# A change to a kernel

A Trainium2 kernel in Tile. Each change is traced through the code before it is run; then its result is given, and at the end why.

## The inputs

From the reference program:

~~~python
D_MODEL = 1024
BATCH = 1
SEQ = 2048
DEPTH = 1
DEC_BATCH = 8
DEC_SEQ = 4
PAST_LEN = 512
PAGE_SIZE = 128
MIX_WIDTH = D_MODEL
DIFF_WIDTH = MIX_WIDTH // 2
RET_WIDTH = MIX_WIDTH - DIFF_WIDTH
DIFF_V_DIM = 128
N_DIFF_HEADS = DIFF_WIDTH // DIFF_V_DIM
DIFF_QK_DIM = DIFF_V_DIM // 2
ROT_DIM = DIFF_QK_DIM // 4
ROPE_THETA = 500000.0
RET_V_DIM = 128
N_RET_HEADS = RET_WIDTH // RET_V_DIM
RET_QK_DIM = RET_V_DIM // 2
RET_THETA = 10000.0
RET_CHUNK = 128
Q_BLOCK = 128
D_FF = -(-8 * D_MODEL // (3 * 256)) * 256
NORM_EPS = 1e-6
SUBLN_EPS = 1e-5
SPLIT_SIZES = (
    N_DIFF_HEADS * 2 * DIFF_QK_DIM,
    N_DIFF_HEADS * 2 * DIFF_QK_DIM,
    N_DIFF_HEADS * DIFF_V_DIM,
    N_RET_HEADS * RET_QK_DIM,
    N_RET_HEADS * RET_QK_DIM,
    N_RET_HEADS * RET_V_DIM,
    RET_WIDTH,
)
IN_WIDTH = sum(SPLIT_SIZES)
SPLIT_POINTS = tuple(int(s) for s in np.cumsum(SPLIT_SIZES)[:-1])
kernel_name = 'hymba_diffattn_retnet_step'
_drawn_inputs = setup_inputs
def setup_inputs(seed: int = 0) -> dict:
    key = jax.random.key(seed)
    ks = jax.random.split(key, 16)
    n_pages = PAST_LEN // PAGE_SIZE
    n_used = DEC_BATCH * n_pages
    n_phys = n_used + max(1, n_used // 4)
    def normal(k, shape, scale):
        return jax.random.normal(k, shape, jnp.float32) * scale
    page_table = jax.random.permutation(ks[0], n_phys)[:n_used].reshape(DEC_BATCH, n_pages).astype(jnp.int32)
    return {
        'x_prompt': normal(ks[1], (BATCH, SEQ, D_MODEL), 1.0),
        'x_sample': normal(ks[2], (DEC_BATCH, DEC_SEQ, D_MODEL), 1.0),
        'cache_diff_k': normal(ks[3], (DEPTH, n_phys, PAGE_SIZE, N_DIFF_HEADS, 2, DIFF_QK_DIM), 1.0),
        'cache_diff_v': normal(ks[4], (DEPTH, n_phys, PAGE_SIZE, N_DIFF_HEADS, DIFF_V_DIM), 1.0),
        'state_ret': normal(ks[5], (DEPTH, DEC_BATCH, N_RET_HEADS, RET_QK_DIM, RET_V_DIM), 0.5),
        'page_table': page_table,
        'norm_mix_g': 1.0 + normal(ks[6], (DEPTH, D_MODEL), 0.02),
        'w_in': normal(ks[7], (DEPTH, D_MODEL, IN_WIDTH), D_MODEL ** -0.5),
        'diff_lambda': normal(ks[8], (DEPTH, 4, DIFF_QK_DIM), 0.1),
        'diff_subln_g': 1.0 + normal(ks[9], (DEPTH, DIFF_V_DIM), 0.02),
        'w_out': normal(ks[10], (DEPTH, MIX_WIDTH, D_MODEL), MIX_WIDTH ** -0.5),
        'norm_ffn_g': 1.0 + normal(ks[11], (DEPTH, D_MODEL), 0.02),
        'w_ffn_in': normal(ks[12], (DEPTH, D_MODEL, 2 * D_FF), D_MODEL ** -0.5),
        'w_ffn_out': normal(ks[13], (DEPTH, D_FF, D_MODEL), D_FF ** -0.5),
        'norm_final_g': 1.0 + normal(ks[14], (D_MODEL,), 0.02),
    }
def setup_inputs(seed=0):
    import zlib
    import numpy as np
    out = dict(_drawn_inputs(seed))
    spreads = {}
    factors = {'diff_subln_g': 4.954, 'norm_ffn_g': 4.475, 'norm_final_g': 2.864}
    for name, (base, spread) in spreads.items():
        noise = np.random.default_rng([zlib.crc32(name.encode()), seed]).standard_normal(out[name].shape)
        drawn = base * np.exp(spread * noise) if base else spread * noise
        out[name] = __import__('jax').numpy.asarray(drawn.astype(out[name].dtype))
    for name, factor in factors.items():
        out[name] = (out[name] * factor).astype(out[name].dtype)
    return out
~~~

## The kernel

This version passes the check below. Parts that the changes do not touch are left out, as marked.

~~~python
import math
from contextlib import ExitStack
from itertools import chain
import numpy as np
import concourse.bacc as bacc
import concourse.bass as bass
import concourse.tile as tile
from concourse import mybir
from concourse.bass_utils import run_bass_kernel_spmd
F32 = mybir.dt.float32
F32R = mybir.dt.float32r
BF16 = mybir.dt.bfloat16
# ... lines 13 to 15 left out
AX = mybir.AxisListType
PSUM = bass.MemoryType.PSUM
DRAM = bass.MemoryType.DRAM
P = 128
S = 2048
DB = 8
DT = 4
NS = DB * DT
T = S + NS
D = 1024
KT = D // P
NQ = S // P
NH = 4
DFF = 2816
NF = DFF // P
PAST = 512
NPG = PAST // P
EPS = 1e-6
SUB_EPS = 1e-5
LAM_INIT = 0.8 - 0.6 * math.exp(-0.3 * 0)
QK_SCALE = 0.125
def bc(ap, axis, shape):
    return ap.unsqueeze(axis).broadcast_to(shape)
class Step:
    def __init__(self, nc, tc, a):
        self.nc, self.tc, self.a = nc, tc, a
    def run(self):
        tc = self.tc
        with (
            tc.tile_pool(name="dram", bufs=1, space=DRAM) as dram,
            tc.tile_pool(name="const", bufs=1) as const,
        ):
            self.qk_d = [dram.tile([2, NH, 2, 2, 64, 512], F32R, name=f"qk_d{g}") for g in range(4)]
            self.cat_d = dram.tile([T, D], F32, name="cat_d")
            self.v_d = dram.tile([S, NH * P], F32, name="v_d")
            self.x2_d = dram.tile([T, D], F32, name="x2_d")
# ... lines 52 to 61 stand in the diff
            self.gate_s = kp.tile([NS, 512], F32, name="gate_s")
            self.rv_s = kp.tile([NS, 512], F32, name="rv_s")
            self.projection()
            self.mixer(keep)
            self.ffn()
    def constants(self, pool):
        nc, a = self.nc, self.a
        def load(name, shape, dt=F32):
            t = pool.tile(shape, dt, name=name)
            nc.gpsimd.dma_start(t, a[name])
            return t
        self.ident = load("ident", [P, P])
        self.identb = load("identb", [P, P], BF16)
# ... lines 75 to 92 stand in the diff
    def rsqrt_mean(self, out, ss, n, eps, eng=None):
        nc = self.nc
        w = out.shape[-1]
        (eng or nc.vector).tensor_scalar(out, ss, 1.0 / n, eps, ALU.mult, ALU.add)
        nc.gpsimd.tensor_tensor(out, out, self.half[: out.shape[0], :w], ALU.pow)
    def split(self, hi, lo, src):
        nc = self.nc
        nc.scalar.copy(hi, src)
        nc.vector.tensor_tensor(lo, src, hi.bitcast(F32), ALU.subtract)
    def rope(self, out, x, t, m, off, width, units):
        nc, rp = self.nc, self.rope_t
        hw = width // 2
        tmp = self.rows.tile([P, units, width], F32, tag="rtmp", name="rtmp", bufs=1)
        cos = rp[:m, t, off : off + width]
        sin = rp[:m, t, off + width : off + 2 * width]
        nc.vector.tensor_tensor(
            tmp[:m, :, :hw], x[:, :, hw:width], bc(sin[:, :hw], 1, [m, units, hw]), ALU.mult
        )
        nc.vector.tensor_tensor(
            tmp[:m, :, hw:], x[:, :, :hw], bc(sin[:, hw:], 1, [m, units, hw]), ALU.mult
        )
        nc.vector.tensor_tensor(
            out[:, :, :width], x[:, :, :width], bc(cos, 1, [m, units, width]), ALU.mult
        )
        nc.vector.tensor_tensor(out[:, :, :width], out[:, :, :width], tmp[:m], ALU.add)
    def projection(self):
        nc, tc, a = self.nc, self.tc, self.a
        order = (1, 2, 0, 3, 5, 4)
        with (
            tc.tile_pool(reuse_waits="tile", name="pa", bufs=1) as pa,
            tc.tile_pool(reuse_waits="tile", name="px", bufs=1) as px,
            tc.tile_pool(reuse_waits="tile", name="pw", bufs=1) as pw,
            tc.tile_pool(reuse_waits="tile", name="rows", bufs=2) as rows,
            tc.tile_pool(reuse_waits="tile", name="early", bufs=2, side="right") as early,
            tc.tile_pool(reuse_waits="tile", name="ps", bufs=1, space=PSUM) as ps,
        ):
            self.rows, self.ps, self.early = rows, ps, early
# ... lines 130 to 138 left out
            for g in range(4):
                tiles = [4 * g + i for i in range(4)] + ([NQ] if g == 0 else [])
# ... lines 141 to 149 left out
                for kp in range(KT // 2):
# ... lines 151 to 154 left out
                    for j in range(2):
                        gk = gmix[:, 2 * kp + j : 2 * kp + j + 1]
                        nc.scalar.activation(h[:, j], xr[:, j], AF.Copy, scale=gk)
                        nc.vector.scalar_tensor_tensor(
                            l[:, j], xr[:, j], gk, h[:, j].bitcast(F32), ALU.mult, ALU.subtract
                        )
                    xh.append(h)
                    xl.append(l)
                    load_w(order[0], kp)
                if g == 0:
# ... lines 165 to 167 left out
                    nc.vector.tensor_tensor(xsr, xsr, bc(gmix, 2, [P, KT, NS]), ALU.mult)
# ... lines 169 to 172 left out
                for i, t in enumerate(tiles):
# ... lines 174 to 179 left out
                n = len(tiles)
                self.rsqrt_mean(rstd[:, :n], ss[:, :n], D, EPS)
                nc.vector.tensor_scalar(rstd8[:, :n], rstd[:, :n], QK_SCALE, None, ALU.mult)
                rqk, gate = {}, {}
                for bi, b in enumerate(order):
# ... lines 185 to 187 left out
                    for i, t in enumerate(tiles):
                        m = NS if t == NQ else P
                        z = ps.tile([P, 512], F32, tag="z", name="z", bufs=3)
# ... lines 191 to 228 left out
    def fold(self, pool, z, n):
# ... lines 230 to 232 left out
        nc.vector.tensor_tensor(zs, z[:NS, :n], zs, ALU.add)
        return zs
    def put_qk(self, b, t, m, z, scale):
        nc, a, rows, ps = self.nc, self.a, self.rows, self.ps
# ... lines 237 to 243 left out
        tp = ps.tile([P, NH, P], F32, tag="tp", name="tp", bufs=2)
# ... lines 245 to 255 left out
        if j == 3:
            for sp, src in ((0, self.qk_hi), (1, self.qk_lo)):
                for mp in range(2):
                    nc.gpsimd.dma_start(
                        self.qk_d[t // 4][b, :, mp, sp].rearrange("h d t -> d h t"),
                        src[64 * mp : 64 * mp + 64],
                    )
    def rope_in_place(self, x, t, m):
# ... lines 264 to 266 left out
        nc.vector.tensor_tensor(tmp[:m, :, :8], x[:, :, 8:16], bc(sin[:, :8], 1, [m, 8, 8]), ALU.mult)
        nc.vector.tensor_tensor(tmp[:m, :, 8:], x[:, :, :8], bc(sin[:, 8:], 1, [m, 8, 8]), ALU.mult)
        nc.vector.tensor_tensor(x[:, :, :16], x[:, :, :16], bc(cos, 1, [m, 8, 16]), ALU.mult)
        nc.vector.tensor_tensor(x[:, :, :16], x[:, :, :16], tmp[:m], ALU.add)
    def put_v(self, t, m, z, scale):
        nc, a = self.nc, self.a
        if t == NQ:
            nc.scalar.activation(self.vs, z[:m], AF.Copy, scale=scale)
            nc.sync.dma_start(a["v_sample"], self.vs)
# ... lines 276 to 280 left out
    def gated_out(self, m, o, gt, dst):
# ... lines 282 to 287 left out
        cat = rows.tile([P, 512], F32, tag="rcat", name="rcat", bufs=2)
        for h in range(NH):
            c = slice(P * h, P * h + P)
            nc.vector.scalar_tensor_tensor(
                cat[:m, c], o[:m, h, :], ss[:m, h : h + 1], gt[:m, c], ALU.mult, ALU.mult
            )
        nc.sync.dma_start(dst, cat[:m])
    def retention(self, t, rot, gt, rv):
        nc, a, rows, ps = self.nc, self.a, self.rows, self.ps
        flat = rot.rearrange("p u d -> p (u d)")
        tp = ps.tile([P, 4, P], F32, tag="tp", name="tp", bufs=2)
# ... lines 299 to 302 left out
        sm = rows.tile([P, NH, P], F32, tag="sm", name="sm", bufs=2)
        ops = []
        for e in range(2):
            r = slice(64 * e, 64 * e + 64)
            sp = ps.tile([P, 2, P], F32, tag="r", name="sp", bufs=3)
            for j in range(2):
                nc.tensor.matmul(sp[:, j, :], rt[r, 2 + j, :], rt[r, j, :], start=True, stop=True)
            nc.vector.tensor_tensor(sm[:, e::2, :], sp, self.rmask[:, e::2, :], ALU.mult)
        for e in range(2):
            r = slice(64 * e, 64 * e + 64)
            op = ps.tile([P, 2, P], F32, tag="r", name="op", bufs=3)
            for j in range(2):
                h = 2 * j + e
                nc.tensor.matmul(
                    op[:, j, :], sm[:, h, :], rv[:, P * h : P * h + P], start=True, stop=self.state is None
# ... lines 318 to 320 left out
            ops.append(op)
        kd = rows.tile([P, NH, 64], F32, tag="kd", name="kd", bufs=2)
        nc.vector.tensor_tensor(kd, rot[:, 4:, :], bc(self.rdec[:, 4:8], 2, [P, NH, 64]), ALU.mult)
        up = ps.tile([P, 2, P], F32, tag="r", name="up", bufs=3)
# ... lines 325 to 327 left out
        st = rows.tile([P, 2, P], F32, tag="state", name="state", bufs=2)
        for j in range(2):
            if self.state is None:
                nc.vector.tensor_copy(st[:, j, :], up[:, j, :])
            else:
                nc.vector.scalar_tensor_tensor(
                    st[:, j, :], self.state[:, j, :], self.rdec[:, 8 + j : 9 + j], up[:, j, :], ALU.mult, ALU.add
                )
        self.state = st
        if t == NQ - 1:
            nc.sync.dma_start(a["ret_prompt"].rearrange("(j p) e -> p j e", p=P), st)
        o = rows.tile([P, NH, P], F32, tag="ro", name="ro", bufs=2)
        for e in range(2):
            nc.vector.tensor_tensor(
                o[:, e::2, :], ops[e], bc(self.rdec[:, e:4:2], 2, [P, 2, P]), ALU.mult
            )
        self.gated_out(P, o, gt, self.cat_d[P * t : P * t + P, 512:])
    def sample_retention(self, pool, ps):
# ... lines 346 to 362 left out
        tp = ps.tile([P, 8, NS], F32, tag="t", name="stp")
# ... lines 364 to 368 left out
        sp = ps.tile([NS, NH, NS], F32, tag="t", name="ssp")
        for h in range(NH):
            nc.tensor.matmul(sp[:, h, :], rt[:64, 4 + h, :], rt[:64, h, :], start=True, stop=True)
        sm = pool.tile([NS, NH, NS], F32, name="ssm")
        nc.vector.tensor_tensor(sm, sp, smask, ALU.mult)
        qm = pool.tile([P, NH, 4, NS], F32, name="sqm")
        for h in range(NH):
            nc.vector.tensor_tensor(qm[:, h], bm, bc(rt[:, h, :], 1, [P, 4, NS]), ALU.mult)
        yield -1.7
        op = ps.tile([NS, NH, P], F32, tag="z", name="sop")
        for h in range(NH):
            nc.tensor.matmul(op[:, h, :], sm[:, h, :], rv[:m, P * h : P * h + P], start=True, stop=False)
# ... lines 381 to 384 left out
        nc.vector.tensor_tensor(o[:m], op, bc(sdec[:, 0:4], 2, [m, NH, P]), ALU.mult)
# ... lines 386 to 388 left out
        nc.vector.tensor_tensor(
# ... lines 390 to 392 left out
            ALU.mult,
        )
        for j in range(4):
            km = pool.tile([NS, NH, 2, 64], F32, tag="skm", name="skm", bufs=1)
            for c in range(2):
                nc.vector.tensor_scalar(
                    km[:, :, c, :], kd[:, :, c, :], bmr[:, 2 * j + c : 2 * j + c + 1], None, ALU.mult
                )
            up = ps.tile([P, NH, P], F32, tag="z", name="sup")
# ... lines 402 to 409 left out
            for h in range(NH):
                nc.vector.scalar_tensor_tensor(
                    sr[:, j, h, :], sr[:, j, h, :], float(self.gamma[h] ** DT), up[:, h, :], ALU.mult, ALU.add
# ... lines 413 to 415 left out
    def decode(self, dc, ps):
        nc, a = self.nc, self.a
        pt = dc.tile([P, DB * NPG], I32, name="pt")
        nc.sync.dma_start(pt, a["pages"].partition_broadcast(P))
# ... lines 420 to 423 left out
        nc.vector.tensor_scalar(ptf, ptf, float(P), piota, ALU.mult, ALU.add)
# ... lines 425 to 433 left out
        nc.vector.scalar_tensor_tensor(coef, dsel[:, 1:2], self.neglam, dsel[:, 0:1], ALU.mult, ALU.add)
# ... lines 435 to 452 left out
        for half in range(2):
            bs = slice(4 * half, 4 * half + 4)
            sn = ps.tile([P, 512], F32, tag="t", name="dsn")
# ... lines 456 to 463 left out
            sm = dc.tile([P, NS], F32, tag="dsm", name="dsm", bufs=1)
            nc.vector.tensor_tensor(sm, sn[:, :NS], dmask[:, half, :], ALU.add)
            sp = ps.tile([P, NPG, P], F32, tag="z", name="dsp")
# ... lines 467 to 478 left out
            mx = dc.tile([P, 2], F32, tag="dmx", name="dmx", bufs=1)
            nc.vector.tensor_reduce(mx[:, 0:1], sp, AX.XY, ALU.max, negate=True)
            nc.vector.tensor_reduce(mx[:, 1:2], sm, AX.X, ALU.max, negate=True)
            yield -0.1
            mn = dc.tile([P, 1], F32, tag="dmn", name="dmn", bufs=1)
            nc.vector.tensor_tensor(mn, mx[:, 0:1], mx[:, 1:2], ALU.min)
            pr = dc.tile([P, PAST + NS], F32, tag="dpr", name="dpr", bufs=1)
            sums = dc.tile([P, 2], F32, tag="dsum", name="dsum", bufs=1)
            nc.scalar.activation(
                pr[:, :PAST], sp.rearrange("p g t -> p (g t)"), AF.Exp, bias=mn, accum_out=sums[:, 0:1]
            )
            nc.scalar.activation(pr[:, PAST:], sm, AF.Exp, bias=mn, accum_out=sums[:, 1:2])
            yield -0.1
            k = dc.tile([P, 1], F32, tag="dk", name="dk", bufs=1)
            nc.vector.tensor_tensor(k, sums[:, 0:1], sums[:, 1:2], ALU.add)
            nc.vector.reciprocal(k, k)
            nc.vector.tensor_tensor(k, k, coef, ALU.mult)
            nc.vector.tensor_scalar(pr, pr, k, None, ALU.mult)
            yield -0.1
            at = dc.tile([P, NPG, P], F32, tag="dat", name="dat", bufs=1)
            atn = dc.tile([NS, P], F32, tag="datn", name="datn", bufs=1)
            tp = ps.tile([P, NPG, P], F32, tag="t", name="dtp")
            for j in range(NPG):
                nc.tensor.matmul(tp[:, j, :], pr[:, P * j : P * j + P], comb, start=True, stop=True)
            tn = ps.tile([NS, P], F32, tag="t", name="dtn")
            nc.tensor.matmul(tn, pr[:, PAST:], comb, start=True, stop=True)
            nc.scalar.copy(at, tp)
            nc.vector.tensor_copy(atn, tn)
            yield -0.1
            op = ps.tile([P, NH, P], F32, tag="z", name="dop")
            nc.tensor.matmul(op.rearrange("p h e -> p (h e)"), atn, self.vs, start=True, stop=False)
            for i in range(4):
                r = slice(32 * i, 32 * i + 32)
                for j in range(NPG):
                    vg = page("vcache", 4 * half + i, j)
                    nc.tensor.matmul(
                        op[r].rearrange("p h e -> p (h e)"), at[:, j, r], vg, start=False, stop=j == NPG - 1
                    )
                    yield 0.87
            od = dc.tile([P, P], F32, tag="dod", name="dod", bufs=1)
            nc.vector.tensor_scalar(od, op[:, 0, :], dsel[:, 2:3], None, ALU.mult)
            for h in range(1, NH):
                nc.vector.scalar_tensor_tensor(od, op[:, h, :], dsel[:, 2 + h : 3 + h], od, ALU.mult, ALU.add)
            ss = dc.tile([P, 1], F32, tag="dss", name="dss", bufs=1)
            junk = dc.tile([P, P], F32, tag="djunk", name="djunk", bufs=1)
            nc.scalar.activation(junk, od, AF.Square, accum_out=ss)
            yield -0.1
            self.rsqrt_mean(ss, ss, P, SUB_EPS, nc.gpsimd)
            yield -0.1
            oc = dc.tile([P, P], F32, tag="doc", name="doc", bufs=2)
            nc.vector.scalar_tensor_tensor(oc, od, ss, self.gsub, ALU.mult, ALU.mult)
            for i in range(4):
                t0 = S + DT * (4 * half + i)
                for h in range(NH):
                    nc.sync.dma_start(
                        self.cat_d[t0 : t0 + DT, P * h : P * h + P],
                        oc[32 * i + DT * h : 32 * i + DT * h + DT, :],
                    )
            yield -0.1
# ... lines 538 to 628 stand in the diff
        self.parts += [(st, 0, cut)] + ([(st, cut, nb)] if cut < nb else [])
    def flush(self):
# ... lines 631 to 645 stand in the diff
        nch = (nk + 1023) // 1024
        mx = aw.tile([P, 2], F32, tag="mx", name="mx", bufs=4)
        chunks = []
        for c in range(nch):
            w = min(1024, nk - 1024 * c)
            sp = ps.tile([P, 1024], F32, tag="s", name="sp", bufs=2)
            for o in range(0, w, 512):
                n = min(512, w - o)
                nn = 256 if n == 128 else n
                k = ks[2 * c + o // 512][:, mp, :nn]
                last = c == nch - 1 and o + 512 >= w
                nc.tensor.matmul(sp[:, o : o + nn], q[:, 2 * mp, sl], k, start=True, stop=False)
                if last:
                    nc.tensor.matmul(sp[:, w - P : w], self.identb, self.maskb, start=False, stop=False)
                nc.tensor.matmul(sp[:, o : o + nn], q[:, 2 * mp + 1, sl], k, start=False, stop=True)
            nc.vector.tensor_reduce(mx[:, c : c + 1], sp[:, :w], AX.X, ALU.max, negate=True)
            chunks.append((sp, w))
        mn = mx[:, 0:1]
        if nch > 1:
            mn = aw.tile([P, 1], F32, tag="mn", name="mn", bufs=4)
            nc.vector.tensor_tensor(mn, mx[:, 0:1], mx[:, 1:2], ALU.min)
        st["mx"] = (chunks, mn)
    def exps(self, st, mp):
        nc, aw = self.nc, self.aw
        chunks, mn = st["mx"]
        ptiles = []
        for c, (sp, w) in enumerate(chunks):
            p = aw.tile([P, 1024], F32, tag=f"p{mp}", name=f"p{mp}", bufs=(5, 3)[mp])
            nc.scalar.activation(
                p[:, :w], sp[:, :w], AF.Exp, bias=mn, accum_out=st["sum"][:, 2 * c + mp : 2 * c + mp + 1]
            )
            ptiles.append((p, w))
        st["p"].append(ptiles)
    def combine(self, st):
        nc, aw = self.nc, self.aw
        nk = P * (st["i"] + 1)
        s4 = st["sum"]
        sm = s4[:, 0:2]
        if nk > 1024:
            nc.vector.tensor_tensor(sm, sm, s4[:, 2:4], ALU.add)
        r = aw.tile([P, 2], F32, tag="rs", name="rs", bufs=3)
        nc.vector.reciprocal(r, sm)
        c = aw.tile([P, 1], F32, tag="cs", name="cs", bufs=3)
        nc.vector.scalar_tensor_tensor(c, sm[:, 0:1], r[:, 1:2], self.neglam, ALU.mult, ALU.mult)
        for (p0, w), (p1, _) in zip(*st["p"]):
            nc.vector.scalar_tensor_tensor(p0[:, :w], p1[:, :w], c, p0[:, :w], ALU.mult, ALU.add)
        st["r"] = r
    def turns(self, st, lo, hi):
        nc, aw = self.nc, self.aw
        pt, ats = st["p"][0], []
        for b0 in range(lo, hi, 4):
            nb = min(4, hi - b0)
            tp = self.psc.tile([P, 4, P], F32, tag="t", name="atp", bufs=2)
# ... lines 699 to 710 stand in the diff
            self.nc.tensor.matmul(
                st["o"],
                ats[(b - lo) // 4][:, (b - lo) % 4, :],
                vs[b // 4][:, b % 4, :],
                start=b == 0,
                stop=b == st["i"],
            )
        if hi == st["i"] + 1 and hi > lo:
            self.finish(st)
# ... lines 720 to 726 stand in the diff
        nc, a = self.nc, self.a
        self.gf = cw.tile([P, D], F32, name="gf")
        nc.sync.dma_start(self.gf, a["gffn"].partition_broadcast(P))
        self.woh, self.wol = [], []
        for k in range(KT):
            wr = cr.tile([P, D], F32, tag="cat", name="wor", bufs=2)
            nc.sync.dma_start(wr, a["w_out"][:, k, :])
            h = cw.tile([P, D], F32R, name=f"woh{k}")
            l = cw.tile([P, D], F32R, name=f"wol{k}")
            yield -0.1
            self.split(h, l, wr)
            self.woh.append(h)
            self.wol.append(l)
    def turn(self, ps, src, m, q, hi, lo):
        nc = self.nc
        tp = ps.tile([P, 4, P], F32, tag="t", name="ctp", bufs=2)
        for j in range(4):
# ... lines 744 to 750 stand in the diff
        tiles = list(tiles)
        def load(t):
            m = NS if t == NQ else P
            cat = cr.tile([P, D], F32, tag="cat", name="cat", bufs=2)
            nc.sync.dma_start(cat[:m], self.cat_d[P * t : P * t + m, :])
            x = cr.tile([P, D], F32, tag="xres", name="xres", bufs=2)
            nc.sync.dma_start(x[:m], a["xr"][P * t : P * t + m, :])
            loaded[t] = (cat, x)
        def prepare(t):
            m = NS if t == NQ else P
            if t == NQ:
                both = cr.tile([P, KT, 2, NS], F32R, tag="chi", name="both_s", bufs=bufs)
                hi, lo = both[:, :, 0], both[:, :, 1]
            else:
                both = None
                hi = cr.tile([P, KT, P], F32R, tag="chi", name="chi", bufs=bufs)
                lo = cr.tile([P, KT, P], F32R, tag="clo", name="clo", bufs=bufs)
            for q in range(2):
                self.turn(ps, loaded[t][0], m, q, hi, lo)
            turned[t] = (both, hi, lo)
        def finish(t, xn):
            m = NS if t == NQ else P
            hi = cr.tile([P, KT, P], F32R, tag="xhi", name="xhi", bufs=1)
            lo = cr.tile([P, KT, P], F32R, tag="xlo", name="xlo", bufs=1)
            for q in range(2):
                self.turn(ps, xn, m, q, hi, lo)
            g = min(t // 4, 3)
            c = P * t - 512 * g
            for s, src in ((0, hi), (1, lo)):
                nc.gpsimd.dma_start(self.x2t_d[g][s, :, :, c : c + m], src[:, :, :m])
        def norm(t):
            cat = loaded[t][0]
            ss = cr.tile([P, NH], F32, tag="nss", name="nss", bufs=2)
            junk = cr.tile([P, P], F32, tag="njunk", name="njunk", bufs=1)
# ... lines 785 to 789 left out
            def scale():
                for h in range(NH):
                    c = slice(P * h, P * h + P)
                    nc.vector.scalar_tensor_tensor(
                        cat[:, c], cat[:, c], ss[:, h : h + 1], self.gsub, ALU.mult, ALU.mult
# ... lines 795 to 797 left out
            self.then.append(square)
            if bufs > 1:
                self.flush()
            return scale
        def stats(t, x):
            m = NS if t == NQ else P
            nc.gpsimd.dma_start(self.x2_d[P * t : P * t + m, :], x[:m])
            ss = cr.tile([P, 1], F32, tag="css", name="css", bufs=2)
            xn = cr.tile([P, D], F32, tag="xn", name="xn", bufs=1)
            def square():
                nc.scalar.activation(xn[:m], x[:m], AF.Square, accum_out=ss[:m])
                self.rsqrt_mean(ss[:m], ss[:m], D, EPS, nc.gpsimd)
            def scale():
                nc.vector.scalar_tensor_tensor(xn[:m], x[:m], ss[:m], self.gf[:m], ALU.mult, ALU.mult)
                return t, xn
            self.then.append(square)
            if bufs > 1:
                self.flush()
            return scale
        load(tiles[0])
        scale = norm(tiles[0])
        yield -0.1
        yield -0.1
        if scale:
            scale()
        prepare(tiles[0])
        yield -1.0
        for idx, t in enumerate(tiles):
            m = NS if t == NQ else P
            mm = 2 * NS if t == NQ else P
            more = tiles[idx + 1] if idx + 1 < len(tiles) else None
            if more is not None:
                load(more)
# ... lines 831 to 837 stand in the diff
                    if t == NQ:
                        lhs = both[:, k].rearrange("p c q -> p (c q)")
                        nc.tensor.matmul(z[:mm], lhs, wh, start=k == 0, stop=False)
                        nc.tensor.matmul(z[:mm], lhs, wl, start=False, stop=k == KT - 1)
                    else:
                        nc.tensor.matmul(z, hi[:, k], wh, start=k == 0, stop=False)
                        nc.tensor.matmul(z, lo[:, k], wh, start=False, stop=False)
                        nc.tensor.matmul(z, hi[:, k], wl, start=False, stop=k == KT - 1)
                    if more is not None and k == 3:
                        if n == 0:
                            scale = norm(more)
                        elif scale:
                            scale()
                    if n == 0 and k == 1 and after:
                        after = after()
                    if n == 0 and k == 5 and after:
                        finish(*after)
                        after = None
                        yield -2.3
                    elif n == 0 and k == 3:
                        yield -0.67
                    elif k < KT - 1:
                        yield 0.67
                nc.vector.tensor_tensor(x[:m, c], z[:m], x[:m, c], ALU.add)
                if t == NQ:
                    nc.vector.tensor_tensor(x[:m, c], z[m:mm], x[:m, c], ALU.add)
                if n == 0:
                    yield 0.67
                elif more is not None and bufs > 1:
                    prepare(more)
            after = stats(t, x)
            if more is not None and bufs == 1:
                prepare(more)
            yield -1.7
        yield -0.1
        after = after()
        yield -0.1
        finish(*after)
        yield -1.0
    def ffn(self):
        tc = self.tc
# ... lines 879 to 887 stand in the diff
                    self.ffn_out(g, fo, hts)
    def ffn_in(self, g):
        nc, a, fx, fw, ps = self.nc, self.a, self.fx, self.fw, self.psf
        t0 = 512 * g
        nt = T - t0 if g == 3 else 512
        cut = [(0, 512)] if nt == 512 else [(0, nt // 2), (nt // 2, nt)]
        xs = [[], []]
        for kp in range(4):
            for s in range(2):
                x = fx.tile([P, 2, 544], F32R, tag=f"fx{s}{kp}", name=f"fx{s}{kp}", bufs=1)
                nc.gpsimd.dma_start(x[:, :, :nt], self.x2t_d[g][s, :, 2 * kp : 2 * kp + 2, :])
                xs[s].append(x)
        hts = []
        for f in range(NF):
            gu = []
            for s in range(2):
                wr = fw.tile([P, KT, P], F32, tag="fwr", name="fwr", bufs=3)
                nc.sync.dma_start(wr, a["w_ffn_in"][f, s])
                wh = fw.tile([P, KT, P], F32R, tag="fwh", name="fwh", bufs=3)
                wl = fw.tile([P, KT, P], F32R, tag="fwl", name="fwl", bufs=3)
                self.split(wh, wl, wr)
                pss = [ps.tile([P, 512], F32, tag="ps", name="fps") for _ in cut]
                for k in range(KT):
                    xh, xl, j = xs[0][k // 2], xs[1][k // 2], k % 2
                    for w, x, first, last in (
                        (wh, xh, k == 0, False),
                        (wh, xl, False, False),
                        (wl, xh, False, k == KT - 1),
                    ):
# ... lines 917 to 923 stand in the diff
                nc.vector.tensor_tensor(ht[:, c0:c1], up[:, : c1 - c0], sg[:, : c1 - c0], ALU.mult)
            hts.append(ht)
        return hts
    def ffn_out(self, g, fo, hts):
        nc, a, ps = self.nc, self.a, self.psf
        t0 = 512 * g
        sample = g == 3
        gfin = fo.tile([P, D], F32, name="gfin")
        nc.sync.dma_start(gfin, a["gfin"].partition_broadcast(P))
        tiles = [(i, P) for i in range(4)] + ([(4, NS)] if sample else [])
        x3 = []
        for i, m in tiles:
            x = fo.tile([P, D], F32, tag="x3", name="x3", bufs=5)
            nc.sync.dma_start(x[:m], self.x2_d[t0 + P * i : t0 + P * i + m, :])
            x3.append(x)
        for n in range(2):
            c = slice(512 * n, 512 * n + 512)
            outs = [ps.tile([P, 512], F32, tag="ps", name="fps") for _ in tiles]
            for f in range(NF):
                vr = fo.tile([P, 512], F32, tag="vr", name="vr", bufs=4)
                nc.sync.dma_start(vr, a["w_ffn_out"][f, :, c])
                vh = fo.tile([P, 512], F32R, tag="vh", name="vh", bufs=3)
                vl = fo.tile([P, 512], F32R, tag="vl", name="vl", bufs=3)
                self.split(vh, vl, vr)
                hh = fo.tile([P, 512], F32R, tag="hh", name="hh", bufs=3)
                hl = fo.tile([P, 512], F32R, tag="hl", name="hl", bufs=3)
# ... lines 950 to 953 left out
                for o, (i, m) in zip(outs, tiles):
# ... lines 955 to 963 left out
            for o, x, (i, m) in zip(outs, x3, tiles):
                nc.vector.tensor_tensor(x[:m, c], o[:m], x[:m, c], ALU.add)
                if m == NS:
                    nc.vector.tensor_tensor(x[:m, c], o[m : 2 * m], x[:m, c], ALU.add)
        for x, (i, m) in zip(x3, tiles):
# ... lines 969 to 972 left out
            nc.vector.scalar_tensor_tensor(y[:m], x[:m], ss[:m], gfin[:m], ALU.mult, ALU.mult)
            r0 = t0 + P * i
            dst = a["y_sample"] if r0 == S else a["y_prompt"][r0 : r0 + m, :]
            nc.sync.dma_start(dst, y[:m])
class _Fill:
    def __init__(self, gen):
        self.gen, self.credit = gen, 0.0
    def slot(self, budget):
        self.credit = min(self.credit + budget, 2.0 * budget)
        while self.credit > 0:
            cost = next(self.gen, None)
            if cost is None:
                return
            self.credit -= abs(cost)
            if cost < 0:
                return
    def finish(self, flush):
        for _ in self.gen:
            flush()
        flush()
class _Tag:
    def __init__(self, pool, bufs):
        self.pool, self.bufs = pool, bufs
    def tile(self, shape, dt, tag, name):
        return self.pool.tile(shape, dt, tag=tag, name=name, bufs=self.bufs[tag])
# ... lines 998 to 1053 left out
def kernel(**inputs):
# ... lines 1055 to 1068 left out
    arrays["lamb"] = v["diff_lambda"][0]
# ... lines 1070 to 1114 left out
~~~

## The check

Each version is built for the chip and then run in the instruction-level simulator with its race detector on. The run must end, and the outputs must be finite and agree with the reference within bounds. A version can fail by a data race, a semaphore race, a deadlock, NaN or inf, wrong values, a read of memory that it has not written, or a refusal by the build. The simulator fills memory that was never written with NaN and refuses most reads of bytes that still belong to an earlier tile. Tile gives a tile its slot at its first write; tiles of one tag take their slots in the order in which the code first writes them, while other ready work may be reordered; a deadlock over slots is found when the kernel is built. The race detector takes semaphore waits and drains, with what follows from them, as order. Queue order serves between TensorE's matmuls and transposes, except in the row-tile case below; on another engine it does not order a compute instruction's write after an earlier compute instruction's read, whatever the distance. It also counts as data races, when nothing orders them, two engines on one PSUM bank and 32-partition quadrant, reads included; two matmuls from different row tiles of one tiling mode into one bank and quadrant; and two Pool instructions in which different Q7 cores both read or both write the same 16 partitions, the cores being counted from each operand's start partition. A wait on an engine's compute instruction covers its earlier compute instructions. Most reads of SBUF or PSUM bytes last written under another tensor's name are refused, padding included.

## Change 1, to the kernel above

~~~diff
--- before.py
+++ after.py
@@ -52,10 +52,10 @@
             self.x2t_d = [
                 dram.tile([2, P, KT, 512 + (NS if g == 3 else 0)], F32R, name=f"x2t_d{g}") for g in range(4)
             ]
-            self.constants(const)
             self.qs_t = const.tile([P, NH, NS], F32, name="qs_t")
             self.ks_t = const.tile([P, NH, NS], F32, name="ks_t")
             self.vs = const.tile([NS, NH * P], F32, name="vs")
+            self.constants(const)
             keep = tc.tile_pool(name="keep", bufs=1)
             kp = keep.__enter__()
             self.rot_s = kp.tile([NS, 8, 64], F32, name="rot_s")
@@ -75,18 +75,18 @@
         self.maskb = load("maskb", [P, P], BF16)
         self.half = pool.tile([P, 8], F32, name="half")
         nc.vector.memset(self.half, -0.5)
-        lamb = pool.tile([P, 4, 64], F32, name="lamb")
-        nc.gpsimd.dma_start(lamb, a["lamb"].partition_broadcast(P))
-        pr = pool.tile([P, 2, 64], F32, name="lampr")
-        for j in range(2):
-            nc.vector.tensor_tensor(pr[:, j], lamb[:, 2 * j], lamb[:, 2 * j + 1], ALU.mult)
-        sm = pool.tile([P, 2], F32, name="lamsm")
-        nc.vector.tensor_reduce(sm, pr, AX.X, ALU.add)
-        ex = pool.tile([P, 2], F32, name="lamex")
-        nc.scalar.activation(ex, sm, AF.Exp)
         self.neglam = pool.tile([P, 1], F32, name="neglam")
-        nc.vector.tensor_tensor(self.neglam, ex[:, 1:2], ex[:, 0:1], ALU.subtract)
-        nc.vector.tensor_scalar(self.neglam, self.neglam, LAM_INIT, None, ALU.subtract)
+        with self.tc.tile_pool(reuse_waits="tile", name="lam", bufs=1) as lam:
+            lamb = lam.tile([P, 4, 64], F32, name="lamb")
+            nc.gpsimd.dma_start(lamb, a["lamb"].partition_broadcast(P))
+            for j in range(2):
+                nc.vector.tensor_tensor(lamb[:, j], lamb[:, 2 * j], lamb[:, 2 * j + 1], ALU.mult)
+            sm = lam.tile([P, 2], F32, name="lamsm")
+            nc.vector.tensor_reduce(sm, lamb[:, 0:2], AX.X, ALU.add)
+            ex = lam.tile([P, 2], F32, name="lamex")
+            nc.scalar.activation(ex, sm, AF.Exp)
+            nc.vector.tensor_tensor(self.neglam, ex[:, 1:2], ex[:, 0:1], ALU.subtract)
+            nc.vector.tensor_scalar(self.neglam, self.neglam, LAM_INIT, None, ALU.subtract)
         self.gsub = pool.tile([P, P], F32, name="gsub")
         nc.gpsimd.dma_start(self.gsub, a["gsub"].partition_broadcast(P))
         nc.vector.tensor_scalar(self.gsub, self.gsub, 1.0 - LAM_INIT, None, ALU.mult)
@@ -538,91 +538,107 @@
     def mixer(self, keep):
         tc = self.tc
         ordered = {mybir.EngineType.PE, mybir.EngineType.Activation, mybir.EngineType.DVE}
-        with ExitStack() as left, ExitStack() as right, ExitStack() as crs:
+        with ExitStack() as left, ExitStack() as right:
             psc = left.enter_context(tc.tile_pool(reuse_waits="tile", name="psc", bufs=2, space=PSUM))
             for key, space in (("av", None), ("aq", None), ("aw", None), ("psa", PSUM)):
                 kw = {"space": space} if space else {}
                 pool = tc.tile_pool(reuse_waits="tile", name=key, bufs=2, side="right", **kw)
                 setattr(self, key, right.enter_context(pool))
             self.psc = psc
-            self.parts, self.prev, self.then = [], None, []
+            self.parts, self.ready, self.prev, self.then = [], [], None, []
             with tc.manual_schedule(engines=ordered):
                 with tc.tile_pool(reuse_waits="tile", name="sret", bufs=1) as sret:
                     tag = _Tag(psc, {"z": 1, "t": 2})
                     fill = _Fill(chain(self.sample_retention(sret, tag), self.decode(sret, tag)))
-                    self.attend(0, 8, fill, 72.0, 2)
+                    self.plan([(0, 8), (8, 12), (12, 16)])
+                    self.attend(fill, 72.0, 2)
                     fill.finish(self.flush)
                 keep.__exit__(None, None, None)
                 cw = left.enter_context(tc.tile_pool(reuse_waits="tile", name="cw", bufs=1))
-                cr = crs.enter_context(tc.tile_pool(reuse_waits="tile", name="cr", bufs=1))
+                cr = left.enter_context(tc.tile_pool(reuse_waits="tile", name="cr", bufs=1))
                 fill = _Fill(chain(self.load_w_out(cw, cr), self.out_rows(cr, psc, [NQ, 0, 1, 2, 3, 4], 1)))
-                self.attend(8, 12, fill, 72.0)
+                self.attend(fill, 72.0)
                 fill = _Fill(chain(fill.gen, self.out_rows(cr, psc, range(5, 12), 1)))
-                self.attend(12, 16, fill, 90.0)
-                self.drain()
+                self.attend(fill, 90.0)
+                self.drain(fill)
                 fill.finish(self.flush)
             right.close()
-            crs.close()
-            with (
-                tc.tile_pool(reuse_waits="tile", name="ct", bufs=1) as ct,
-                tc.tile_pool(reuse_waits="tile", name="pst", bufs=1, space=PSUM, side="right") as pst,
-            ):
-                _Fill(self.out_rows(ct, pst, range(12, 16), 2)).finish(self.flush)
-    def load_head(self, lo, hi, h):
-        nc, aq = self.nc, self.aq
-        ks, vs, qs = [], [], []
-        def keys(c):
-            k = aq.tile([P, 2, 512], F32R, tag="kst", name="kst", bufs=8)
-            nc.gpsimd.dma_start(
-                k, self.qk_d[c][1, h].rearrange("m s d t -> (s d) m t")
-            )
-            ks.append(k)
+            with tc.tile_pool(reuse_waits="tile", name="pst", bufs=1, space=PSUM, side="right") as pst:
+                _Fill(self.out_rows(cr, psc, range(12, 16), 1, pst)).finish(self.flush)
+    def load_k(self, b):
+        hd = self.blocks[b]
+        for c in range(hd["hi"] // 4):
+            k = self.aq.tile([P, 2, 512], F32R, tag="kst", name="kst", bufs=8)
+            self.nc.gpsimd.dma_start(k, self.qk_d[c][1, hd["h"]].rearrange("m s d t -> (s d) m t"))
+            hd["k"].append(k)
+    def load_v(self, b, last):
+        hd = self.blocks[b]
+        h = hd["h"]
+        for c in range(len(hd["v"]), min(last, hd["hi"] // 4)):
             v = self.av.tile([P, 4, P], F32, tag="vv", name="vv", bufs=6)
-            nc.sync.dma_start(
+            self.nc.sync.dma_start(
                 v, self.v_d.rearrange("(n p) c -> p n c", p=P)[:, 4 * c : 4 * c + 4, P * h : P * h + P]
             )
-            vs.append(v)
-        keys(0)
-        for u in range((hi - lo) // 2):
-            q = self.av.tile([P, 4, 256], F32R, tag="qd", name="qd", bufs=3)
-            t0 = P * lo + 256 * u
-            for s in range(2):
-                nc.gpsimd.dma_start(
-                    q[64 * s : 64 * s + 64],
-                    self.qk_d[t0 // 512][0, h].rearrange("m c d t -> d (m c) t")[:, :, t0 % 512 : t0 % 512 + 256],
-                )
-            qs.append(q)
-            if u == 1:
-                for c in range(1, hi // 4):
-                    keys(c)
-        return ks, vs, qs
-    def attend(self, lo, hi, fill, cost, lag=0):
-        units = [(h, i) for h in range(NH) for i in range(lo, hi)]
-        nxt = self.load_head(lo, hi, 0)
-        for n, (h, i) in enumerate(units):
-            if i == lo:
-                head = nxt
-                if h + 1 < NH:
-                    nxt = self.load_head(lo, hi, h + 1)
-            st = {"i": i, "h": h, "q": (i - lo) // 2, "head": head, "p": [], "mx": []}
+            hd["v"].append(v)
+    def load_q(self):
+        if not self.q_todo:
+            return
+        hd, t0 = self.q_todo.pop(0)
+        q = self.av.tile([P, 4, 256], F32R, tag="qd", name="qd", bufs=3)
+        for s in range(2):
+            self.nc.gpsimd.dma_start(
+                q[64 * s : 64 * s + 64],
+                self.qk_d[t0 // 512][0, hd["h"]].rearrange("m c d t -> d (m c) t")[:, :, t0 % 512 : t0 % 512 + 256],
+            )
+        hd["q"].append(q)
+    def plan(self, spans):
+        self.blocks = [
+            {"lo": lo, "hi": hi, "h": h, "k": [], "v": [], "q": []} for lo, hi in spans for h in range(NH)
+        ]
+        self.q_todo = [(hd, P * t) for hd in self.blocks for t in range(hd["lo"], hd["hi"], 2)]
+        self.block = 0
+        self.load_k(0)
+        self.load_q()
+        self.load_v(0, 3)
+    def attend(self, fill, cost, lag=0):
+        lo, hi = self.blocks[self.block]["lo"], self.blocks[self.block]["hi"]
+        units = [(b, i) for b in range(self.block, self.block + NH) for i in range(lo, hi)]
+        self.block += NH
+        for b, i in units:
+            head = self.blocks[b]
+            j = i - lo
+            if j % 2 == 0:
+                self.load_q()
+            if j == 2:
+                self.load_v(b, 4)
+                if b + 1 < len(self.blocks):
+                    self.load_k(b + 1)
+                    self.load_v(b + 1, 3 if hi - lo == 8 or hi == 12 and b + 1 < self.block else 2)
+            st = {"i": i, "h": head["h"], "q": j // 2, "head": head, "p": [], "mx": []}
             st["sum"] = self.aw.tile([P, 4], F32, tag="sum", name="sum", bufs=4)
             for mp in range(2):
                 self.scores(st, mp)
                 if mp == 0 and self.prev:
                     self.combine(self.prev)
                 if len(self.parts) > lag + 2:
-                    part = self.parts.pop(0)
-                    self.values(*part, self.turns(*part))
-                part = self.parts.pop(0) if len(self.parts) > lag else None
-                ats = self.turns(*part) if part else None
-                fill.slot(cost / (2 * len(units)))
+                    self.turn_part()
+                if len(self.parts) > lag:
+                    self.turn_part()
                 self.exps(st, mp)
-                self.flush()
+                self.value_parts()
                 if mp == 0 and self.prev:
                     self.push(self.prev)
-                if part:
-                    self.values(*part, ats)
+                fill.slot(cost / (2 * len(units)))
+                self.flush()
             self.prev = st
+    def turn_part(self):
+        if len(self.ready) > 1:
+            self.values(*self.ready.pop(0))
+        part = self.parts.pop(0)
+        self.ready.append((*part, self.turns(*part)))
+    def value_parts(self, keep=1):
+        while len(self.ready) > keep:
+            self.values(*self.ready.pop(0))
     def push(self, st):
         nb = st["i"] + 1
         cut = min(nb, (nb + 7) // 8 * 4)
@@ -631,15 +647,21 @@
         todo, self.then = self.then, []
         for f in todo:
             f()
-    def drain(self):
+    def drain(self, fill):
         self.combine(self.prev)
         self.push(self.prev)
-        for part in self.parts:
-            self.values(*part, self.turns(*part))
+        while self.parts:
+            fill.slot(1.0)
+            self.flush()
+            self.turn_part()
+            self.value_parts()
+        fill.slot(1.0)
+        self.flush()
+        self.value_parts(0)
     def scores(self, st, mp):
         nc, aw, ps = self.nc, self.aw, self.psa
         i = st["i"]
-        ks, _, qs = st["head"]
+        ks, qs = st["head"]["k"], st["head"]["q"]
         q = qs[st["q"]]
         nk = P * (i + 1)
         sl = slice(P * (i % 2), P * (i % 2) + P)
@@ -699,12 +721,12 @@
             for j in range(nb):
                 b = b0 + j
                 nc.tensor.transpose(tp[:, j, :], pt[b // 8][0][:, P * (b % 8) : P * (b % 8) + P], self.ident)
-            at = aw.tile([P, 4, P], F32, tag="at", name="at", bufs=3)
+            at = aw.tile([P, 4, P], F32, tag="at", name="at", bufs=4)
             nc.scalar.copy(at[:, :nb], tp[:, :nb])
             ats.append(at)
         return ats
     def values(self, st, lo, hi, ats):
-        vs = st["head"][1]
+        vs = st["head"]["v"]
         if lo == 0:
             st["o"] = self.psa.tile([P, P], F32, tag="o", name="op", bufs=1)
         for b in range(lo, hi):
@@ -720,7 +742,7 @@
     def finish(self, st):
         nc, aw = self.nc, self.aw
         h, i = st["h"], st["i"]
-        o = aw.tile([P, P], F32, tag="os", name="os", bufs=4)
+        o = aw.tile([P, P], F32, tag="os", name="os", bufs=3)
         nc.scalar.activation(o, st["o"], AF.Copy, scale=st["r"][:, 0:1])
         nc.scalar.dma_start(self.cat_d[P * i : P * i + P, P * h : P * h + P], o)
     def load_w_out(self, cw, cr):
@@ -744,7 +766,7 @@
             c = P * (4 * q + j)
             nc.tensor.transpose(tp[:, j, :m], src[:m, c : c + P], self.ident[:m, :m])
         self.split(hi[:, 4 * q : 4 * q + 4, :m], lo[:, 4 * q : 4 * q + 4, :m], tp[:, :, :m])
-    def out_rows(self, cr, ps, tiles, bufs):
+    def out_rows(self, cr, ps, tiles, bufs, zps=None):
         nc, a = self.nc, self.a
         loaded, turned = {}, {}
         after = None
@@ -831,7 +853,7 @@
             both, hi, lo = turned.pop(t)
             x = loaded.pop(t)[1]
             for n in range(2):
-                z = ps.tile([P, 512], F32, tag="z", name="cz", bufs=2 * bufs - 1)
+                z = (zps or ps).tile([P, 512], F32, tag="z", name="cz", bufs=3 if zps else 1)
                 c = slice(512 * n, 512 * n + 512)
                 for k in range(KT):
                     wh, wl = self.woh[k][:, c], self.wol[k][:, c]
@@ -879,9 +901,10 @@
         with (
             tc.tile_pool(reuse_waits="tile", name="fw", bufs=2, side="right") as fw,
             tc.tile_pool(reuse_waits="tile", name="fx", bufs=1, side="right") as fx,
+            tc.tile_pool(reuse_waits="tile", name="fh", bufs=1, side="right") as fh,
             tc.tile_pool(reuse_waits="tile", name="psf", bufs=8, space=PSUM) as ps,
         ):
-            self.fx, self.fw, self.psf = fx, fw, ps
+            self.fx, self.fh, self.fw, self.psf = fx, fh, fw, ps
             for g in range(4):
                 hts = self.ffn_in(g)
                 with tc.tile_pool(reuse_waits="tile", name="fo", bufs=2) as fo:
@@ -917,7 +940,7 @@
                         for pt, (c0, c1) in zip(pss, cut):
                             nc.tensor.matmul(pt[:, : c1 - c0], w[:, k], x[:, j, c0:c1], start=first, stop=last)
                 gu.append(pss)
-            ht = fx.tile([P, 544], F32, tag=f"ht{f}", name=f"ht{f}", bufs=1)
+            ht = self.fh.tile([P, 544], F32, tag=f"ht{f}", name=f"ht{f}", bufs=1)
             for gp, up, (c0, c1) in zip(gu[0], gu[1], cut):
                 sg = fw.tile([P, 512], F32, tag="sg", name="sg", bufs=2)
                 nc.scalar.activation(sg[:, : c1 - c0], gp[:, : c1 - c0], AF.Silu)
~~~

### Trace

1. The diff, hunk by hunk.
- `run`: `self.constants(const)` moves below three `const.tile` calls.
- `constants`: lambda tiles move to pool `lam`; products go in place into `lamb[:, j]`.
- `mixer`: one `plan` over three spans; `cr` joins `left`; `drain(fill)`; tiles 12..15 use `cr`, `psc`, `bufs` 1, with `pst` for tag "z".
- `load_head` becomes `load_k` ("kst", 8), `load_v` ("vv", 6), `load_q` ("qd", 3).
- `attend`: new `ready` list; `values` delayed; `fill.slot` and `flush` move to the end of each step.
- `scores`, `values`: dictionary lookups.
- "at" 3 to 4 buffers, "os" 4 to 3.
- `out_rows`: "z" has 3 buffers in `zps`, else 1.
- `ffn`: "ht" tiles move to pool `fh`.

2. In-place lambda. j=0 writes slice 0 from slices 0 and 1; j=1 writes slice 1 from slices 2 and 3. Is slice 1 overwritten before j=0 reads it? Both accesses are to slice 1 of one tile, and Tile makes the write wait for the earlier read of the same bytes. `lamb[:, 0:2]` then holds both products, shape [P,2,64]. `neglam` stays in `pool`. Values are unchanged.

3. Numbering: a step is s = 2n + mp for global unit n. Unit n is pushed at step 2n+2. Units with i<4 have `cut` = nb and push one part; i≥4 push two (cut 4 for nb 5..8, 8 for nb 9..16).

4. First attend, lag 2, head 0. Pushes: u0 at s2, u1 s4, u2 s6. Turns need more than 2 parts: u0 at s7, u1 s9 (u3 pushed s8), then u4a,b pushed s10, u2 s11, u3 s12, u4a s13, u4b s14, u5a s15, and one part per step. `value_parts(keep=1)` issues `values` for a part one turn later: u0 at s9, u1 at s11, u4b at s15.

5. "vv", 6 slots. `plan` loads b0 chunks 0,1 (`min(3, 8//4)`). At j==2 of b0, b1 gets two; at j==2 of b1, b2 gets two: six tiles. At j==2 of b2 tiles 7, 8 reuse b0's slots, read out a whole head earlier. At b3, j==2: `hi - lo == 8` gives `load_v(4, 3)`, three chunks of 12//4; tiles 9..11 replace b1 c0, c1, b2 c0. Is b2 c0 finished? Its last reader is u7a of b2. With b3 starting at relative step 0: u7 pushed at 2; turns u6a 1, u6b 2, u7a 3; `values` u7a at 4, after the load in program order, but the load is a sync-queue DMA that waits and nothing at step 4 needs it. No cycle.

6. Blocks 4..7 (three chunks): b4, j==2 loads tiles 12..14 over b2 c1, b3 c0, c1, drained by then under lag 0. b7: `b + 1 < self.block` is 8<8, false, so two chunks of b8; b8 at j==2 adds chunks 2, 3. Does a `values` index chunk 2 of b8 earlier? u0 is pushed at step 2, part (0,8) turned at 3 and (8,13) at 4, after the load; `values` (0,8) uses chunks 0, 1 only. The list is filled in time. Live then: b8 four plus b9 two is six; the displaced b7 chunks have their last reader (u3b of b7, turned step 4 at the latest, valued one turn later) independent of the loads. Closed.

7. "kst", 8 slots: at most 4+4 chunks, and the displaced block's scores are issued already. "qd", 3 slots: one tile ahead, so unit j=0 loads the next; the tile three back was read two pairs ago. `q_todo` empty is handled.

8. "at", 4 buffers. A part has at most two `at` tiles. `turn_part` values the oldest when `ready` has two, so at most two parts are live at a new turn's end: one held plus one new is 4 tiles. In the double-pop case: ready 1, turn gives 2, the second `turn_part` first values one. Four suffices.

9. "o", 1 PSUM buffer: parts are valued in order, `finish` follows the last part. The next unit's first matmul waits on the ACT copy issued before it.

10. "rs", 3 buffers, is untouched by the diff but its lifetime grows. `r` is written in `combine` (DVE `reciprocal`) for unit n at step 2n+2, before that step's turns and values; it is read in `finish` (ACT, `scale=st["r"][:, 0:1]`). r of u0: combine s2, finish s9 (step 4). r3 is the fourth tile: combine(u3) at s8. Its slot is r0's, freed only after finish(u0), issued at s9.

11. Is there a cycle under `manual_schedule` with PE, ACT, DVE ordered? DVE at s8: reduce of scores(u4,0), then combine(u3), whose `reciprocal(r, sm)` blocks until finish(u0) completes. ACT order: exps(u4,0) at s8, then s9: `at` copy for u1, exps(u4,1), then finish(u0), since `self.exps(st, mp)` precedes `self.value_parts()`. exps(u4,1) needs `bias=mn` from `tensor_reduce(mx...)` of scores(u4,1), a DVE instruction of s9, queued behind the blocked reciprocal. So reciprocal r3 waits for finish(u0), which follows exps(u4,1) on ACT, which waits for the DVE reduce behind reciprocal r3. The cycle is closed.

12. Cross-check with the passing code, where the same `bufs=3` holds. There u0 was popped at the same s7 and `self.values(*part, ats)` ran in the same step, so finish(u0) came at s7, before combine(u3) at s8. u1: finish s9, before combine(u4) at s10. The old order fitted three buffers exactly; the new one adds two steps. Rechecking s8 in the new code: `parts` after s7 is [u1,u2], length 2, not above lag 2, so no turn; `ready` is [u0], `keep=1` holds it. s9: turn u1, ready has 2, exps, then values u0. The count stands.

13. Could other work free the slot? `flush` and `fill.slot` never call `values`. The body of `manual_schedule` is not printed; the code's comment-free name and engine set give program order on the three engines, and the design of the interleave rests on it.

14. Remaining places. "p0" 5 buffers: turns happen at the same or earlier positions than before. PSUM in the tail: `psc` "t" 2 and "z" 1, plus `pst` "z" 3, six banks. Tile 0 to 4 loads of `cat_d` in `out_rows` follow their writers: last finishes of span one fall early in b4, behind decode-free weight loading; tiles 8..11 of head 3 finish near b8 step 5, while the fill has not yet reached tile 5. `fh` holds the same bytes as before; "at" adds 2 KiB, "os" saves 0.5 KiB; the SBUF total cannot be formed from the printed lines.

15. Weighing. The "rs" cycle at steps 8 and 9 of the first attend is fixed by program order and is a slot deadlock that the build should find. A space refusal is possible but cannot be shown. The forecast is a deadlock.

Verdict before the run: it deadlocks (chance of passing: 10 in 100).

### Result

The version deadlocked.

~~~text
DeadlockException: Deadlock detected!
Tile vv_6271 (needed by I-6272, InstDMACopy from kernel.py::579) is waiting for a slot of tag 'vv' (without tag= or offset=, a tile's tag is its name) of pool 'av' (bufs=6); all of that tag's slots are held by vv_5139, vv_5141, vv_5244, vv_5246, vv_5796, vv_5798.
Tile wor_7329 (needed by I-7330, InstDMACopy from kernel.py::755) is waiting for a slot of tag 'cat' of pool 'cr' (bufs=2); all of that tag's slots are held by wor_7237, wor_7285.
Tile xres_8000 (needed by I-8001, InstDMACopy from kernel.py::779) is waiting for a slot of tag 'xres' (without tag= or offset=, a tile's tag is its name) of pool 'cr' (bufs=2); all of that tag's slots are held by xres_7617, xres_7757.
Tile kst_6792 (needed by I-6793, InstDMACopy from kernel.py::572) is waiting for a slot of tag 'kst' (without tag= or offset=, a tile's tag is its name) of pool 'aq' (bufs=8); all of that tag's slots are held by kst_5132, kst_5134, kst_5240, kst_5242, kst_5792, kst_5794, kst_6267, kst_6269.
Tile qd_5656 (needed by I-5657, InstDMACopy from kernel.py::589) is waiting for a slot of tag 'qd' (without tag= or offset=, a tile's tag is its name) of pool 'av' (bufs=3); all of that tag's slots are held by qd_5237, qd_5343, qd_5512.
Tile rs_5355 (needed by I-5356, InstReciprocal from kernel.py::709) is waiting for a slot of tag 'rs' (without tag= or offset=, a tile's tag is its name) of pool 'aw' (bufs=3); all of that tag's slots are held by rs_5206, rs_5255, rs_5298.
If the tiles on a line above must be live at the same time, raise bufs= for their tag or give some of them another tag.
  line 1123, in kernel: with tile.TileContext(nc, schedule_with_timeline_sim=True) as tc:
~~~

## Trying a fix

Steps 10 to 12 found it: rs_5355 is u3's `reciprocal` output at s8, and rs_5206, rs_5255, rs_5298 are held for u0 to u2. The vv, kst, qd, wor and xres lines follow from the stall. A fourth "rs" buffer keeps the delayed `values`.

~~~diff
--- before.py
+++ after.py
@@ -706,5 +706,5 @@
         if nk > 1024:
             nc.vector.tensor_tensor(sm, sm, s4[:, 2:4], ALU.add)
-        r = aw.tile([P, 2], F32, tag="rs", name="rs", bufs=3)
+        r = aw.tile([P, 2], F32, tag="rs", name="rs", bufs=4)
         nc.vector.reciprocal(r, sm)
         c = aw.tile([P, 1], F32, tag="cs", name="cs", bufs=3)
~~~

With four buffers u4's reciprocal at s10 follows u0's finish at s9. At the head boundary u7 finishes at s23 and u11 combines at s24; u8 finishes at s25, u12 combines at s26. At most four stay live, and lag 0 needs fewer. The extra tile is 8 bytes per partition before padding. The space total with "at" at 4 and `cr` kept open is the remaining risk; a pass is likelier. Chance of passing: 77 in 100.

The patched version passed the check.

The pass confirms that a fourth "rs" slot clears the stall, and that the other waits followed from it, since their slot counts are unchanged. The space total builds too. The patched version was not run on a chip. The patch cures the fault and gives up only the small extra tile. Calling `value_parts(0)` inside `attend` is another place to mend, but it would take back the delay of `values`. No run tested that.

## Why change 1 failed

The rule comes from the code and the message: a slot returns only after the tile's last reader, and under `manual_schedule` PE, ACT and DVE keep code order. A buffer count is too small where the read that would free a slot waits, directly or through other instructions, on work queued behind the write that needs that slot. Here `finish` of u0 came behind `exps` of u4, whose row maximum stood on DVE behind the reciprocal of u3. A write that merely precedes the freeing read in the code only waits, as long as that read is not itself queued behind it and does not wait, directly or through other instructions, on it or on work queued behind it. The passing kernel was protected by `self.values(*part, ats)`, which ran in the step that turned the part, so the oldest `finish` came before the next `combine`.

On a chip. The build stops while the instructions are being ordered, so no program exists and nothing reaches a chip.

The trace in hindsight. The forecast was right. Steps 10 and 11 decided it, and step 12 named what protected the passing code. Step 5 miscounts: "u7 pushed at 2" and "`values` u7a at 4". The turns stand, but u7 is pushed at 0, and `values` of u7a comes at 5: at 4 only two parts wait, so under lag 2 no turn is made. For the same reason the "one part per step" of step 4 ends for head 0 at s19: s20 turns nothing, and u7b is turned at s21. Its closing still holds, as the patched version keeps "vv" at 6. Step 13 assumed code order under `manual_schedule` without printed lines; the message bears it out. Step 14's `cat_d` ordering rested on estimates (the last of tiles 8..11 of head 3 finishes at b8 step 3, not 5). Its space doubt is settled: the patched version, with one more "rs" buffer, builds.

To carry over. When a change delays a consumer stage in a manually ordered pipeline, recount the live tiles of every tag that the delayed stage reads, tags outside the diff included. Check that the freeing read is not queued behind work that depends on the blocked writer's engine.
